# Two hybrid mixing layers, dense feed-forward block, top-two mixture of experts

A Trainium2 kernel in Tile, and a series of changes to it. Each change is traced through the code, then its result is given.

Weights reach the kernel through a Stream: `loads` fetches raw tiles by DMA, `split` turns each that has no `fn` into a high and a low F32R part (`wh`, `wl`), and `next` hands out the pairs first in, first out. TensorE forms most large products from three matmuls over high and low parts into PSUM banks of kinds "a", "d" and "t"; ScalarE and VectorE evacuate, normalise and split the results. `mixing` runs projections, rotary attention, a Fourier branch and a short convolution, then merges the three under sigmoid gates; `dense_ffn` and a routed expert stage follow. Small pieces of work are postponed with `defer`, `tick` and the `tail` list so that they fall between matmul groups. Tile supplies the semaphores and makes a tile's first write wait until the earlier owner of its slot or bytes is released.

## The inputs

The reference program's inputs, by name, type and shape:

~~~text
x: float32 [1, 256, 1024]
c: float32 [1, 1024]
ctx: float32 [1, 256, 1024]
c_ctx: float32 [1024]
w_mod: float32 [2, 1024, 6144]
b_mod: float32 [2, 6144]
g_pre_mix: float32 [2, 1024]
g_post_mix: float32 [2, 1024]
g_pre_ffn: float32 [2, 1024]
g_post_ffn: float32 [2, 1024]
w_in: float32 [2, 1024, 5888]
attn_sink: float32 [2, 8]
w_conv: float32 [2, 3, 512]
w_attn_o: float32 [2, 512, 1024]
w_fnet: float32 [2, 512, 1024]
w_conv_out: float32 [2, 512, 1024]
w_o: float32 [2, 1024, 1024]
w_ff_gate: float32 [1, 1024, 2816]
w_ff_up: float32 [1, 1024, 2816]
w_ff_down: float32 [1, 2816, 1024]
w_router: float32 [1, 1024, 8]
b_router: float32 [1, 8]
w_exp_gate: float32 [1, 8, 1024, 3584]
w_exp_up: float32 [1, 8, 1024, 3584]
w_exp_down: float32 [1, 8, 3584, 1024]
~~~

## The kernel

This version passes the check below. Parts that the changes do not touch are left out, as marked.

~~~python
from contextlib import ExitStack
from collections import deque
import concourse.bass as bass
import concourse.tile as tile
from concourse import mybir
from concourse._compat import with_exitstack
F32 = mybir.dt.float32
F32R = mybir.dt.float32r
BF16 = mybir.dt.bfloat16
I32 = mybir.dt.int32
AF = mybir.ActivationFunctionType
OP = mybir.AluOpType
AX = mybir.AxisListType
D = 1024
KD = 8
EPS = 1e-6
NE = 8
DFF = 2816
NFF = DFF // 128
DEX = 3584
NJ = DEX // 512
CAP = 128
Z_Q, Z_K, Z_V, Z_F, Z_CX, Z_CB, Z_CC, Z_G = 0, 4, 5, 6, 10, 14, 18, 22
FF_PARTS = (8, 8, 6)
SM = {}
# ... lines 26 to 29 left out
SM_W = _off
AHEAD = 3
class Stream:
    def __init__(self, nc, raws, hl_pool, shape, ahead):
        self.nc = nc
        self.raws = raws
        self.hl_pool = hl_pool
        self.shape = shape
        self.ahead = ahead
        self.items = []
        self.raw = {}
        self.hl = deque()
        self.i_dma = 0
        self.i_do = 0
        self.spare = []
    def add(self, ap, fn=None):
        self.items.append((ap, fn))
    def loads(self):
        while self.i_dma < len(self.items) and len(self.raw) < len(self.raws):
            pool = self.raws[self.i_dma % len(self.raws)]
            t = pool.tile(self.shape, F32, name="raw", tag="raw")
            self.nc.sync.dma_start(out=t, in_=self.items[self.i_dma][0])
            self.raw[self.i_dma] = t
            self.i_dma += 1
    def split(self, t):
        pool = self.spare.pop(0) if self.spare else self.hl_pool
        h = pool.tile(self.shape, F32R, name="wh", tag="wh")
        l = pool.tile(self.shape, F32R, name="wl", tag="wl")
        self.nc.scalar.copy(h, t)
        self.nc.vector.tensor_sub(l, t, h)
        return h, l
    def one(self):
        fn = self.items[self.i_do][1]
        t = self.raw.pop(self.i_do)
        self.i_do += 1
        if fn is None:
            self.hl.append(self.split(t))
        else:
            fn(t)
        self.loads()
        return fn is None
    def pump(self, n=None):
        n = self.ahead if n is None else n
        self.loads()
        while len(self.hl) < n and self.i_do < len(self.items):
            self.one()
    def next(self):
        if not self.hl:
            self.pump(1)
        u = self.hl.popleft()
        self.pump()
        return u
def together(*gens):
    gens = list(gens)
    while gens:
        for g in list(gens):
            if next(g, None) is None:
                gens.remove(g)
def run(gen):
    for _ in gen:
        pass
@with_exitstack
def hybrid_kernel(ctx: ExitStack, tc: tile.TileContext, a: dict, out: bass.AP):
    nc = tc.nc
    PSUM = bass.MemoryType.PSUM
    def pool(name, bufs=1, side=None, space=None):
        kw = {"side": side} if side else {}
        if space is not None:
            kw["space"] = space
        return tc.tile_pool(name=name, bufs=bufs, **kw)
# ... lines 100 to 107 left out
    def bank(kind="a"):
        p = {"a": ps_a, "d": ps_d, "t": ps_t}[kind]
        return p.tile([128, 512], F32, name="bk" + kind, tag="bk" + kind)
    sm = cst.tile([128, SM_W], F32)
    nc.sync.dma_start(out=sm, in_=a["small"])
    ident = cst.tile([128, 128], F32)
    nc.sync.dma_start(out=ident, in_=a["ident"])
    x0s = ctx.enter_context(ExitStack())
    def smv(nm_, pat=None, **kw):
        v = sm[:, SM[nm_][0]:SM[nm_][1]]
        return v.rearrange(pat, **kw) if pat else v
    bmod = smv("bmod", "p (l v k) -> p l v k", l=2, v=6)
    gcol = smv("g", "p (n l k) -> p n l k", n=4, l=2)
    wconv = smv("wconv", "p (l c j) -> p l c j", l=2, c=4)
    sink = smv("sink", "p (l h) -> p l h", l=2)
    ones = cst.tile([128, 128], F32)
    nc.vector.memset(ones, 1.0)
    sil = cst.tile([128, KD, 2], F32)
    nc.scalar.activation(out=sil, in_=smv("cc", "p (k s) -> p k s", s=2), func=AF.Silu)
    silr = mp.tile([128, 2, D], F32, name="silr")
    for s, nm in enumerate(("c", "cctx")):
        src = a[nm]
        nc.gpsimd.dma_start(out=silr[:, s], in_=bass.AP(tensor=src.tensor, offset=src.offset, ap=[[0, 128], [1, D]]))
    nc.scalar.activation(out=silr, in_=silr, func=AF.Silu)
    junk = mp.tile([128, D], F32, name="junk")
    modc = [cst.tile([128, 6, 2, KD], F32, name=f"modc{l}") for l in range(2)]
    Scol = {}
    Hcol = {}
    GG = {}
# ... lines 137 to 140 left out
    def mod_finish(l, v, ns, ks, src=None):
        d = modc[l][:, v, :ns, ks]
        n = ks.stop - ks.start
        nc.vector.tensor_add(d, d if src is None else src, bmod[:, l, v, None, ks].to_broadcast([128, ns, n]))
        gi = {1: 0, 2: 1, 4: 2, 5: 3}.get(v)
        if gi is not None:
            g = gcol[:, gi, l, None, ks].to_broadcast([128, ns, n])
            if v in (1, 4):
                nc.vector.scalar_tensor_tensor(d, d, 1.0, g, op0=OP.add, op1=OP.mult)
            else:
                nc.vector.tensor_mul(d, d, g)
    def mod_unit(l, v, m, ns, form):
        def go(t):
            for s in range(ns):
                nc.vector.scalar_tensor_tensor(junk, t, 1.0, silr[:, s], op0=OP.mult, op1=OP.mult,
                                               accum_out=modc[l][:, v, s, m:m + 1])
            if m == 7:
                mod_finish(l, v, ns, slice(0, 8))
                if form != "col":
                    mod_rows(l, v, ns, form)
        return go
    def mod_rows(l, v, ns, name):
        GG[l, v] = (mp if l == 0 else late[0]).tile([128, ns, D], F32, name=name, tag=name)
        def diag(s, c):
            dg = mp.tile([128, 4, 128], F32, name="dg", tag="dg")
            for j in range(4):
                k = 4 * c + j
                nc.scalar.activation(out=dg[:, j], in_=ident, func=AF.Copy, scale=modc[l][:, v, s, k:k + 1])
            def mm():
                p = bank("t")
                nc.tensor.matmul(p, lhsT=ones, rhs=dg.rearrange("p j c -> p (j c)"), start=True, stop=True)
                evac(GG[l, v][:, s, c * 512:c * 512 + 512], p)
            defer(1, mm)
        for i, (s, c) in enumerate([(s, c) for s in range(ns) for c in range(2)]):
            defer(1 + 2 * i, lambda s=s, c=c: diag(s, c))
    pend = []
    def defer(n, fn):
        pend.append([n, fn])
    def tick():
        due = []
        for e in pend:
            e[0] -= 1
            if e[0] <= 0:
                due.append(e)
        for e in due:
            pend.remove(e)
            e[1]()
    def flush():
        while pend:
            tick()
    flip = [0]
    def evac(o, i):
        flip[0] ^= 1
        if flip[0]:
            nc.scalar.copy(o, i)
        else:
            nc.vector.tensor_copy(o, i)
    def split_act(hd, ld, src):
        nc.scalar.copy(hd, src)
        nc.vector.tensor_sub(ld, src, hd)
    def rinv_of(sp, ss):
        r = sp.tile([128, 1], F32, name="rinv", tag="rinv", bufs=4)
        nc.vector.tensor_scalar(r, ss, 1.0 / D, EPS, op0=OP.mult, op1=OP.add)
        nc.scalar.activation(out=r, in_=r, func=AF.Sqrt)
        nc.vector.reciprocal(r, r)
        return r
    def pre_norm(sp, xt, keep=None):
        xn = sp.tile([128, D], F32, name="xn", tag="xn", bufs=2)
        ss = sp.tile([128, 1], F32, name="ss", tag="ss", bufs=4)
        nc.scalar.activation(out=xn, in_=xt, func=AF.Square, accum_out=ss)
        yield 1
        r = rinv_of(sp, ss)
        yield 1
        nc.scalar.activation(out=xn, in_=xt, func=AF.Copy, scale=r[:, 0:1])
        if keep is not None:
            keep.append(xn)
        yield 1
    def to_fm(sp, xn, t, S, Hc, hH, hL):
        s = t // 2
        y = sp.tile([128, KD, 128], F32, name="yfm", tag="yfm")
        ps = []
        for c in range(2):
            p = bank("t")
            for j in range(4):
                k = c * 4 + j
                nc.tensor.transpose(p[:, j * 128:(j + 1) * 128], xn[:, k * 128:(k + 1) * 128], ident)
            ps.append(p)
        yield 1
        for j in range(4):
            for c in range(2):
                k = c * 4 + j
                pj = ps[c][:, j * 128:(j + 1) * 128]
                if c == 0:
                    nc.vector.tensor_scalar(y[:, k], pj, S[:, s, k:k + 1], Hc[:, s, k:k + 1], op0=OP.mult, op1=OP.add)
                else:
                    nc.scalar.activation(out=y[:, k], in_=pj, func=AF.Identity, scale=S[:, s, k:k + 1],
                                         bias=Hc[:, s, k:k + 1])
            if j == 1:
                yield 1
        yield 1
        tok = slice(t * 128, t * 128 + 128)
        nc.scalar.copy(hH[:, :, tok], y)
        yield 1
        nc.vector.tensor_sub(hL[:, :, tok], y, hH[:, :, tok])
        yield 1
    def post_norm(sp, p0, p1, xt, gg):
        jk = sp.tile([128, 512], BF16, name="jk", tag="jk")
        ss = sp.tile([128, 2], F32, name="ss2", tag="ss2", bufs=4)
        nc.scalar.activation(out=jk, in_=p0, func=AF.Square, accum_out=ss[:, 0:1])
        nc.scalar.activation(out=jk, in_=p1, func=AF.Square, accum_out=ss[:, 1:2])
        yield 1
        s1 = sp.tile([128, 1], F32, name="ss", tag="ss", bufs=4)
        nc.vector.tensor_add(s1, ss[:, 0:1], ss[:, 1:2])
        r = rinv_of(sp, s1)
        yield 1
        for c, p in enumerate((p0, p1)):
            sl = slice(c * 512, c * 512 + 512)
            u = sp.tile([128, 512], F32, name="upd", tag="upd")
            nc.vector.scalar_tensor_tensor(u, p, r[:, 0:1], gg[:, sl], op0=OP.mult, op1=OP.mult)
            nc.vector.tensor_add(xt[:, sl], xt[:, sl], u)
            yield 1
    def both_norms(sp, p0, p1, xt, gg, keep):
        yield from post_norm(sp, p0, p1, xt, gg)
        yield from pre_norm(sp, xt, keep)
    dummy = cst.tile([128, 1], F32)
    nc.vector.memset(dummy, 1.0)
    def table(func):
        nc.scalar.activation(out=dummy, in_=dummy, func=func)
    def mm3(p, lh, ll, rh, rl, first, last):
        nc.tensor.matmul(p, lhsT=lh, rhs=rh, start=first, stop=False)
        nc.tensor.matmul(p, lhsT=lh, rhs=rl, start=False, stop=False)
        nc.tensor.matmul(p, lhsT=ll, rhs=rh, start=False, stop=last)
    def fm_tile(p, w, nk, XH, XL, tok, c0=0, width=128):
        wh, wl = (u[:, :nk * width].rearrange("p (k c) -> p k c", c=width) for u in w)
        for k in range(nk):
            mm3(p, wh[:, k, c0:c0 + 128], wl[:, k, c0:c0 + 128], XH[:, k, tok], XL[:, k, tok], k == 0, k == nk - 1)
# ... lines 277 to 279 left out
    def z_order(l):
        o = [Z_K, Z_V] + [Z_Q + j for j in range(4)]
        for c in range(4):
            o += [Z_CX + c, Z_CC + c, Z_CB + c]
        return o + [Z_F + g for g in range(4)]
    def mods(l, todo):
        return [(a["wmodc"][l, v * 8 + m], mod_unit(l, v, m, ns, form)) for v, ns, form in todo for m in range(8)]
    def weave(units, extra):
        n, m = len(units), len(extra)
        d = 0
        for i, u in enumerate(units):
            while d < m and d * n <= i * m:
                ws.add(*extra[d])
                d += 1
            ws.add(u)
        for e in extra[d:]:
            ws.add(*e)
    def layer_units(l):
        u = [a["win"][l, i] for i in z_order(l)]
        for mpair in range(4):
            u.append(a["wao"][l, mpair])
            u.append(a["wfn"][l, mpair])
            u.append(a["wco"][l, mpair])
            for m in (2 * mpair, 2 * mpair + 1):
                for b in range(3):
                    u.append(a["win"][l, Z_G + b * 8 + m])
        return u
    weave(layer_units(0), mods(0, [(2, 2, "gg"), (3, 2, "col"), (4, 2, "col")]))
    for i in range(8):
        ws.add(a["wo"][0, i])
    ff_units = []
    m0 = 0
    for n in FF_PARTS:
        for m in range(m0, m0 + n):
            ff_units += [a["wfg"][m], a["wfu"][m]]
        for m in range(m0, m0 + n):
            ff_units.append(a["wfd"][m])
        m0 += n
    weave(ff_units, mods(0, [(5, 2, "gg")]) + mods(1, [(0, 2, "col"), (1, 2, "col")]))
# ... lines 319 to 322 left out
    hH = hp.tile([128, KD, 512], F32R, name="hH", tag="hH")
    hL = hp.tile([128, KD, 512], F32R, name="hL", tag="hL")
    def load_x(xp0, xp1, q=None):
        x = [p.tile([128, D], F32, name=f"x{t}") for t, p in enumerate((xp0, xp0, xp1, xp1))]
        for t in range(4):
            src = a["x"] if t < 2 else a["ctx"]
            (q or nc.sync).dma_start(out=x[t], in_=src[(t % 2) * 128:(t % 2) * 128 + 128, :])
            yield x
    with ExitStack() as es:
# ... lines 332 to 336 left out
        def load_w0(n):
            for _ in range(n):
                i = len(w0)
                if i == len(units):
                    return
                k, v = units[i]
                t = w0p.tile([128, 1024], F32, name="w0", tag="w0")
                nc.sync.dma_start(out=t, in_=a["wmodk"][k] if v == 0 else a["wmodc"][0, KD + k])
                w0.append(t)
        lx = load_x(xp, xp)
        for t in range(4):
            x = next(lx)
            load_w0(2)
        p_first = bank("d")
        xT = sp.tile([128, KD, 512], F32, name="xT")
        n_done = 0
        def column(k):
            t, u = w0[2 * k], w0[2 * k + 1]
            tv = t.rearrange("p (k c) -> p k c", c=128)
            for kk in range(KD):
                nc.tensor.matmul(p_first[:, 2 * k:2 * k + 2], lhsT=tv[:, kk], rhs=sil[:, kk, :],
                                 start=(kk == 0), stop=(kk == KD - 1))
            for s in range(2):
                nc.vector.scalar_tensor_tensor(junk, u, 1.0, silr[:, s], op0=OP.mult, op1=OP.mult,
                                               accum_out=modc[0][:, 1, s, k:k + 1])
            mod_finish(0, 0, 2, slice(k, k + 1), src=p_first[:, 2 * k:2 * k + 2, None])
            mod_finish(0, 1, 2, slice(k, k + 1))
        def affine(k):
            for s in range(2):
                xv = xT[:, k, s * 256:(s + 1) * 256]
                nc.vector.tensor_scalar(xv, xv, Scol[0, 1][:, s, k:k + 1], Hcol[0, 1][:, s, k:k + 1],
                                        op0=OP.mult, op1=OP.add)
            split_act(hH[:, k], hL[:, k], xT[:, k])
        for t in range(4):
            keep = []
            run(pre_norm(sp, x[t], keep))
            column(t)
            load_w0(2)
# ... lines 375 to 387 left out
        ws.pump()
    tail = []
    def run_tail(n=1):
        for _ in range(n):
            if tail:
                tail.pop(0)()
    xres = [None]
    xps = ExitStack()
    def mixing(l, ntok):
# ... lines 397 to 399 left out
        order = z_order(l)
        bes = ExitStack()
        bp = bes.enter_context(pool(f"br{l}"))
        at = bp.tile([128, 4, ntok], F32, name="at")
        co = bp.tile([128, 4, ntok], F32, name="co")
        ses = ExitStack()
        sp = ses.enter_context(pool(f"at{l}"))
        qH = sp.tile([128, 4, ntok], F32R, name="qH")
        qL = sp.tile([128, 4, ntok], F32R, name="qL")
        kH = sp.tile([128, 512], F32R, name="kH")
        kL = sp.tile([128, 512], F32R, name="kL")
        vT = sp.tile([128, 4, 128], F32, name="vT")
        rot = sp.tile([128, 128], F32, name="rot")
        cs = sp.tile([128, 2, 256], F32, name="cs")
        maskb = sp.tile([128, 2, 128], F32, name="maskb")
        for nm, t in (("rot", rot), ("cs", cs), ("maskb", maskb)):
            nc.gpsimd.dma_start(out=t, in_=a[nm])
        def rope(dst):
            p = bank("t")
            nc.tensor.matmul(p[:, :256], lhsT=rot, rhs=dst, start=True, stop=True)
            t1 = sp.tile([128, 256], F32, name="rt", tag="rt", bufs=2)
            nc.vector.tensor_mul(t1, p[:, :256], cs[:, 1])
            nc.vector.tensor_mul(dst, dst, cs[:, 0])
            nc.vector.tensor_add(dst, dst, t1)
        cur = {}
        def conv(c, p):
            u = cur["cx"]
            nc.vector.tensor_mul(u, p, u)
            y = co[:, c]
            nc.vector.tensor_scalar(y, u, wconv[:, l, c, 1:2], None, op0=OP.mult)
            uv = u.rearrange("p (s n) -> p s n", n=256)
            yv = y.rearrange("p (s n) -> p s n", n=256)
            nc.vector.scalar_tensor_tensor(yv[:, :, 1:], uv[:, :, :255], wconv[:, l, c, 0:1], yv[:, :, 1:],
                                           op0=OP.mult, op1=OP.add)
            nc.vector.scalar_tensor_tensor(yv[:, :, :255], uv[:, :, 1:], wconv[:, l, c, 2:3], yv[:, :, :255],
                                           op0=OP.mult, op1=OP.add)
        def z_done(i, p):
            if i <= Z_V:
                n = ntok if i < Z_K else 512
                z = sp.tile([128, 512], F32, name="zt", tag="zt", bufs=2)
                nc.scalar.activation(out=z[:, :n], in_=p[:, :n], func=AF.Copy, scale=0.125 if i < Z_K else 1.0)
                def rest():
                    if i == Z_V:
                        p = bank("t")
                        for t in range(4):
                            nc.tensor.transpose(p[:, t * 128:(t + 1) * 128], z[:, t * 128:(t + 1) * 128], ident)
                        evac(vT, p.rearrange("p (t c) -> p t c", c=128))
                        return
                    rope(z[:, :256])
                    if i == Z_K:
                        split_act(kH, kL, z)
                    else:
                        split_act(qH[:, i], qL[:, i], z[:, :ntok])
                defer(1, rest)
            elif i < Z_CX:
                evac(fz[0][:, i - Z_F], p[:, :ntok])
            elif i < Z_CB:
                cx = sp.tile([128, ntok], F32, name="cx", tag="cx", bufs=2)
                nc.scalar.copy(cx, p[:, :ntok])
                cur["cx"] = cx
            elif i >= Z_CC:
                conv(i - Z_CC, p[:, :ntok])
            else:
                nc.vector.tensor_mul(co[:, i - Z_CB], co[:, i - Z_CB], p[:, :ntok])
        def z_tile(i, kind):
            p = bank(kind)
            n = 512 if i in (Z_K, Z_V) else ntok
            fm_tile(p[:, :n], ws.next(), KD, hH, hL, slice(0, n))
            z_done(i, p)
            tick()
        fz = [None]
        if last:
            st = [(i, bank("a"), ws.next()) for i in order[:2]]
            for i, p, w in st:
                fm_tile(p[:, :256], w, KD, hH, hL, slice(0, 256))
            ws.ahead = AHEAD
            for n, i in enumerate(order[2:6]):
                z_tile(i, "d")
                if n == 0:
                    run_tail()
# ... lines 480 to 483 left out
        else:
            for i in order[:6]:
                z_tile(i, "a")
        def attention():
            batches = [(0, 0), (0, 1)] + ([] if last else [(1, 0), (1, 1)])
            P = {}
            def geom(b):
                s, qt = b
                k0, nk = (0, 4) if s == 0 else (2, 2)
                return s, qt, k0, nk, slice(s * 256 + qt * 128, s * 256 + qt * 128 + 128)
            def scores(b, kv):
# ... lines 495 to 497 left out
                mx = sp.tile([128, 4], F32, name="mx", tag="mx", bufs=2)
                sl = []
                for j in range(4):
# ... lines 501 to 506 left out
                    nc.vector.reduce_max(out=mx[:, j:j + 1], in_=sc, axis=AX.X)
                    sl.append(sc)
                return sl, mx
            def soft(b, kv, st):
                s, qt, k0, nk, tk = geom(b)
                sl, mx = st
                sk = sink[:, l, kv * 4:kv * 4 + 4]
                nm = sp.tile([128, 4], F32, name="nm", tag="nm", bufs=2)
                den = sp.tile([128, 4], F32, name="den", tag="den", bufs=2)
                es_ = sp.tile([128, 4], F32, name="es", tag="es", bufs=2)
                nc.vector.tensor_tensor(mx, mx, sk, op=OP.max)
                nc.vector.tensor_scalar(nm, mx, -1.0, None, op0=OP.mult)
                nc.vector.tensor_add(es_, sk, nm)
                p = sp.tile([128, 4, 512], F32, name="P", tag="P", bufs=2)
# ... lines 521 to 530 left out
            def pv(b, o):
                s, qt, k0, nk, tk = geom(b)
                PT = {}
                def tr(kt):
                    for kv in range(2):
                        p = bank("t")
                        for j in range(4):
                            nc.tensor.transpose(p[:, j * 128:(j + 1) * 128], P[b, kv][:, j, kt * 128:(kt + 1) * 128],
                                                ident)
                        t = sp.tile([128, 512], F32, name="PT", tag="PT", bufs=4)
                        evac(t, p)
                        PT[kt, kv] = t
                def mm(kt):
                    for kv in range(2):
                        r = slice(kv * 64, kv * 64 + 64)
                        nc.tensor.matmul(o[r, :], lhsT=vT[:, k0 + kt, r], rhs=PT[kt, kv],
                                         start=(kt == 0), stop=(kt == nk - 1))
                tr(0)
                for kt in range(nk):
                    if kt + 1 < nk:
                        tr(kt + 1)
                    mm(kt)
                nc.scalar.copy(at[:, :, tk], o.rearrange("p (j t) -> p j t", t=128))
            st = scores(batches[0], 0)
            soft(batches[0], 0, st)
            yield
            for n, b in enumerate(batches):
                st = scores(b, 1)
                soft(b, 1, st)
                yield
                st = None
                if n + 1 < len(batches):
                    st = scores(batches[n + 1], 0)
                yield
                pv(b, bank("d"))
                if st is not None:
                    soft(batches[n + 1], 0, st)
                yield
        att = attention()
        nfill = order[6:18]
        steps = 3 * nt + 1
        done = 0
        flush()
        for n, i in enumerate(nfill):
            while done < steps and done * len(nfill) <= n * steps:
                next(att, None)
                done += 1
            z_tile(i, "d")
        for _ in att:
            pass
        flush()
        ses.close()
        es = ExitStack()
        brp = es.enter_context(pool(f"bs{l}", side="right"))
        sH = brp.tile([128, 3, 4, ntok], F32R, name="sH")
        sL = brp.tile([128, 3, 4, ntok], F32R, name="sL")
        atH, fnH, coH = (sH[:, i] for i in range(3))
        atL, fnL, coL = (sL[:, i] for i in range(3))
        with pool(f"ff{l}") as sp:
            fz[0] = sp.tile([128, 4, ntok], F32, name="fz")
            cdsd = sp.tile([128, 256], F32, name="cdsd")
            cnsn = sp.tile([128, 2, 2, 256], F32, name="cnsn")
            for nm, t in (("cdsd", cdsd), ("cnsn", cnsn)):
                nc.gpsimd.dma_start(out=t, in_=a[nm])
            for n, i in enumerate(order[18:]):
                z_tile(i, "d")
                for h in ((atH, atL, at), (coH, coL, co)):
                    split_act(h[0][:, n], h[1][:, n], h[2][:, n])
            A = {}
            def st1(g):
                A[g] = sp.tile([128, nt, 256], F32, name="fA", tag="fA", bufs=2)
                for t2 in range(nt // 2):
                    p = bank("t")
                    for t in range(2):
                        tt = 2 * t2 + t
                        nc.tensor.matmul(p[:, t * 256:(t + 1) * 256], lhsT=fz[0][:, g, tt * 128:(tt + 1) * 128],
                                         rhs=cdsd, start=True, stop=True)
                    evac(A[g][:, 2 * t2:2 * t2 + 2], p.rearrange("p (t c) -> p t c", c=256))
            def st2(g):
                p = bank("d")
                for s in range(ntok // 256):
                    o = p[:, s * 256:(s + 1) * 256]
                    for n2 in range(2):
                        for part in range(2):
                            nc.tensor.matmul(o, lhsT=A[g][:, 2 * s + n2, part * 128:(part + 1) * 128],
                                             rhs=cnsn[:, part, n2], start=(n2 == 0 and part == 0),
                                             stop=(n2 == 1 and part == 1))
                split_act(fnH[:, g], fnL[:, g], p[:, :ntok])
            st1(0)
            for g in range(4):
                if g + 1 < 4:
                    st1(g + 1)
                st2(g)
        bes.close()
        mes = ExitStack()
        mgp = mes.enter_context(pool(f"mg{l}"))
        mgH = mgp.tile([128, KD, ntok], F32R, name="mgH")
        mgL = mgp.tile([128, KD, ntok], F32R, name="mgL")
        allt = slice(0, ntok)
        with pool(f"gs{l}") as sp:
            for mpair in range(4):
                wb = [ws.next() for _ in range(3)]
                for mm in range(2):
                    m = 2 * mpair + mm
                    acc = sp.tile([128, ntok], F32, name="acc", tag="acc")
                    for b, (bH, bL) in enumerate(((atH, atL), (fnH, fnL), (coH, coL))):
                        pg = bank("a")[:, :ntok]
                        fm_tile(pg, ws.next(), KD, hH, hL, allt)
                        sg = sp.tile([128, ntok], F32, name="sg", tag="sg", bufs=2)
                        nc.scalar.activation(out=sg, in_=pg, func=AF.Sigmoid)
                        py = bank("d")[:, :ntok]
                        fm_tile(py, wb[b], 4, bH, bL, allt, c0=mm * 128, width=256)
                        if b == 0:
                            nc.vector.tensor_mul(acc, py, sg)
                        else:
                            nc.vector.tensor_mul(sg, py, sg)
                            nc.vector.tensor_add(acc, acc, sg)
                    split_act(mgH[:, m], mgL[:, m], acc)
                    tick()
        flush()
        es.close()
        if l == 0:
            xp0 = ctx.enter_context(pool("xr0", side="right"))
# ... lines 654 to 662 left out
        if l == 0:
            hH = hp.tile([128, KD, 512], F32R, name="hH", tag="hH")
            hL = hp.tile([128, KD, 512], F32R, name="hL", tag="hL")
        def wo_mm(p, w, u, t):
            wh, wl = (v.rearrange("p (k c) -> p k c", c=512) for v in w)
            tok = slice(t * 128, t * 128 + 128)
            for k2 in range(2):
                k = u * 2 + k2
                nc.tensor.matmul(p, lhsT=mgH[:, k, tok], rhs=wh[:, k2], start=(k == 0), stop=False)
                nc.tensor.matmul(p, lhsT=mgL[:, k, tok], rhs=wh[:, k2], start=False, stop=False)
                nc.tensor.matmul(p, lhsT=mgH[:, k, tok], rhs=wl[:, k2], start=False, stop=(k == 7))
        wc = []
        xns = []
        ws.ahead = 0
        table(AF.Sqrt)
        def fin(t):
            return both_norms(sp, pc[t][0], pc[t][1], xr[t], gg[:, t // 2], xns)
        def fm(t):
            return to_fm(sp, xns[t], t, Scol[0, 2], Hcol[0, 2], hH, hL)
        pc = {}
        for t in range(nt):
            pc[t] = [bank("da"[t % 2]) for _ in range(2)]
            for u in range(8):
                if t == 0:
                    wc.append(ws.next())
                wo_mm(pc[t][u // 4], wc[u], u % 4, t)
                if t == 1 and u == 0:
                    run(fin(0))
                if t >= 2 and u == 1:
                    together(fin(t - 1), fm(t - 2))
                if t == nt - 1 and u == 4:
                    ws.ahead = 2
                    ws.pump()
        if l == 0:
            tail.append(lambda: together(fin(3), fm(2)))
            def rest():
                run(fm(3))
                wes.close()
            tail.append(rest)
            xes.close()
            mes.close()
        else:
            run(post_norm(sp, pc[1][0], pc[1][1], xr[1], gg[:, 0]))
            xes.close()
            wes.close()
            mes.close()
    def dense_ffn():
# ... lines 710 to 712 left out
        with pool("ffn") as fp:
            f = fp.tile([128, 4, D], F32, name="f")
# ... lines 715 to 717 left out
            for part, n in enumerate(FF_PARTS):
                hdH = fp.tile([128, 8, 512], F32R, name="hdH", tag="hdH")
                hdL = fp.tile([128, 8, 512], F32R, name="hdL", tag="hdL")
                def hidden(i, pg, pu):
                    sg = fp.tile([128, 512], F32, name="fsg", tag="fsg", bufs=2)
                    nc.scalar.activation(out=sg, in_=pg, func=AF.Silu)
                    nc.vector.tensor_mul(sg, sg, pu)
                    split_act(hdH[:, i], hdL[:, i], sg)
                i = 0
                if part == 0:
                    ws.ahead = 1
                    st = []
                    for u in range(6):
                        if u >= 4:
                            ws.ahead = 0
                        st.append((bank("da"[u < 4]), ws.next()))
                        fm_tile(st[u][0][:, :256], st[u][1], KD, hH, hL, slice(0, 256))
                        if u == 1:
                            run_tail()
                    run_tail()
                    table(AF.Silu)
                    for u, (p, w) in enumerate(st):
                        fm_tile(p[:, 256:], w, KD, hH, hL, slice(256, 512))
                        if u % 2:
                            hidden(u // 2, st[u - 1][0], p)
                            ws.ahead = min(u // 2 + 1, AHEAD)
                            ws.pump()
                    i = 3
                while i < n:
                    pg, pu = bank("a"), bank("a")
                    fm_tile(pg, ws.next(), KD, hH, hL, slice(0, 512))
                    fm_tile(pu, ws.next(), KD, hH, hL, slice(0, 512))
                    hidden(i, pg, pu)
                    tick()
                    i += 1
                def down(p, w, i, t, c):
                    tok = slice(t * 128, t * 128 + 128)
                    sl = slice(c * 512, c * 512 + 512)
                    wh, wl = w
                    nc.tensor.matmul(p, lhsT=hdH[:, i, tok], rhs=wh[:, sl], start=(i == 0), stop=False)
                    nc.tensor.matmul(p, lhsT=hdL[:, i, tok], rhs=wh[:, sl], start=False, stop=False)
                    nc.tensor.matmul(p, lhsT=hdH[:, i, tok], rhs=wl[:, sl], start=False, stop=(i == n - 1))
                if part < 2:
                    pf = [[bank("a"), None] for _ in range(4)]
                    for t, kd in enumerate("ddtt"):
                        pf[t][1] = bank(kd)
                    for i in range(n):
                        w = ws.next()
                        for t in range(4):
                            for c in range(2):
# ... lines 768 to 777 left out
            hH = hp.tile([128, KD, 512], F32R, name="hH", tag="hH")
            hL = hp.tile([128, KD, 512], F32R, name="hL", tag="hL")
# ... lines 780 to 784 left out
            table(AF.Sqrt)
            def fin(t):
                return both_norms(sp, f[:, t, :512], f[:, t, 512:], xr[t], gg[:, t // 2], xns)
            def fm(t):
                return to_fm(sp, xns[t], t, Scol[1, 1], Hcol[1, 1], hH, hL)
            ws.ahead = 0
            for t in range(4):
                pt = [bank("d" if t == 2 else "a") for _ in range(2)]
                for i in range(n):
                    if t == 0:
                        wd.append(ws.next())
                    for c in range(2):
                        down(pt[c], wd[i], i, t, c)
                    if t >= 2 and i == 1:
                        together(fin(t - 1), fm(t - 2))
                if t == 3:
                    ws.ahead = 2
                    ws.pump()
                for c in range(2):
                    d = f[:, t, c * 512:c * 512 + 512]
                    nc.vector.tensor_add(d, pt[c], d)
                if t == 0:
                    run(fin(0))
            run(fin(3))
            hes.close()
            tail.append(lambda: run(fm(2)))
            def rest():
                run(fm(3))
                nes.close()
                xps.close()
                late[0] = ctx.enter_context(pool("late", side="right"))
            tail.append(rest)
    mixing(0, 512)
    dense_ffn()
    mixing(1, 256)
    xr = xres[0]
    dense.close()
    mo = ctx.enter_context(pool("mo"))
    rp = ctx.enter_context(pool("mraw", 5))
    mh = ctx.enter_context(pool("mhl", 3))
    iota = cst.tile([128, CAP], F32)
    nc.gpsimd.iota(iota, pattern=[[1, CAP]], base=0, channel_multiplier=0, allow_small_or_imprecise_dtypes=True)
    onesb = cst.tile([128, 128], BF16)
    nc.vector.memset(onesb, 1.0)
    trib = cst.tile([128, 128], BF16)
    nc.vector.memset(trib, 1.0)
    nc.gpsimd.affine_select(out=trib, in_=trib, pattern=[[1, 128]], compare_op=OP.is_gt, fill=0.0, base=0,
                            channel_multiplier=-1)
    h2H = mo.tile([128, 2, D], F32R, name="h2H")
    h2L = mo.tile([128, 2, D], F32R, name="h2L")
    f = mo.tile([128, 2, D], F32, name="fm")
    lg = mo.tile([128, 2, NE], F32, name="lg")
    gate = mo.tile([128, 2, NE], F32, name="gate")
    mask = mo.tile([128, 2, NE], F32, name="mask")
    maskh = mo.tile([128, 2, NE], BF16, name="maskh")
    rank = mo.tile([128, 2, NE], F32, name="rank")
    nc.vector.memset(f, 0.0)
    wr = smv("wr", "p (k e) -> p k e", e=NE)
    with pool("rt") as sp:
        for t in range(2):
            keep = []
            run(pre_norm(sp, xr[t], keep))
            xn = keep[0]
            nc.vector.tensor_mul(xn, xn, GG[1, 4][:, 0])
            nc.vector.tensor_add(xn, xn, GG[1, 3][:, 0])
            split_act(h2H[:, t], h2L[:, t], xn)
            hf = sp.tile([128, KD, 128], F32, name="hf", tag="hf")
# ... lines 852 to 861 left out
        def small(n, w=NE, dt=F32):
            return sp.tile([128, 2, w], dt, name=n)
# ... lines 864 to 866 left out
        for r in range(2):
            m = small(f"m{r}", 1)
            nc.vector.reduce_max(out=m, in_=lg, axis=AX.X)
            e = small(f"e{r}")
            nc.vector.tensor_tensor(e, lg, m.to_broadcast([128, 2, NE]), op=OP.is_equal)
            nc.vector.tensor_mul(e, e, erev)
            b = small(f"b{r}", 1)
            nc.vector.reduce_max(out=b, in_=e, axis=AX.X)
            nc.vector.tensor_tensor(e, e, b.to_broadcast([128, 2, NE]), op=OP.is_equal)
            mv.append(m)
            oh.append(e)
            if r == 0:
                nc.vector.scalar_tensor_tensor(lg, e, -3.0e38, lg, op0=OP.mult, op1=OP.add)
        dl = small("dl", 1)
        nc.vector.tensor_sub(dl, mv[1], mv[0])
        nc.scalar.activation(out=dl, in_=dl, func=AF.Exp)
        w1 = small("w1", 1)
        nc.vector.tensor_scalar(w1, dl, 1.0, None, op0=OP.add)
        nc.vector.reciprocal(w1, w1)
        nc.vector.tensor_mul(dl, dl, w1)
# ... lines 887 to 898 left out
        nc.vector.scalar_tensor_tensor(rank, p[:, :2 * NE].rearrange("p (t e) -> p t e", e=NE), 1.0, mask,
                                       op0=OP.add, op1=OP.mult)
        nc.vector.tensor_scalar(rank, rank, -1.0, None, op0=OP.add)
        cnt = mo.tile([128, NE + 1], I32, name="cnt")
        mxc = mo.tile([128, 1], F32, name="mxc")
# ... lines 904 to 906 left out
    def prep(e, base):
        P = mo.tile([128, 2, CAP], F32R, name="P1", tag="P1", bufs=2)
        rk = rank
        if base:
            rk = mo.tile([128, 2, NE], F32, name="rk2", tag="rk2")
            nc.vector.tensor_scalar(rk, rank, float(-base), None, op0=OP.add)
        for t in range(2):
            nc.vector.tensor_scalar(P[:, t], iota, rk[:, t, e:e + 1], None, op0=OP.is_equal)
        xH = mo.tile([128, KD, CAP], F32R, name="xeH", tag="xeH", bufs=2)
        xL = mo.tile([128, KD, CAP], F32R, name="xeL", tag="xeL", bufs=2)
# ... lines 917 to 925 left out
        PT = mo.tile([128, 256], F32R, name="PT1", tag="PT1", bufs=2)
# ... lines 927 to 933 left out
        gs = mo.tile([128, 1], F32, name="gs", tag="gs", bufs=2)
        nc.scalar.copy(gs, p[:, 256:257])
        return xH, xL, PT, gs
    def experts(stream, which, base):
        seq = [(e, j) for e in which for j in range(NJ)]
        for i, ej in enumerate(seq):
            for h in range(2):
                stream.add(a["weg"][ej[0], ej[1], h])
# ... lines 942 to 951 left out
        def combine(e, py, pr_):
            xH, xL, PT, gs = pr_
            yH = mo.tile([128, D], F32R, name="yH", tag="yH")
            yL = mo.tile([128, D], F32R, name="yL", tag="yL")
            for c in range(2):
                sl = slice(c * 512, c * 512 + 512)
                nc.scalar.activation(out=yH[:, sl], in_=py[c], func=AF.Copy, scale=gs[:, 0:1])
                nc.vector.scalar_tensor_tensor(yL[:, sl], py[c], gs[:, 0:1], yH[:, sl], op0=OP.mult, op1=OP.subtract)
            def late():
                for t in range(2):
                    for c in range(2):
                        sl = slice(c * 512, c * 512 + 512)
                        p = bank("t")
                        nc.tensor.matmul(p, lhsT=PT[:, t * 128:(t + 1) * 128], rhs=yH[:, sl], start=True, stop=False)
                        nc.tensor.matmul(p, lhsT=PT[:, t * 128:(t + 1) * 128], rhs=yL[:, sl], start=False, stop=True)
                        nc.vector.tensor_add(f[:, t, sl], p, f[:, t, sl])
            defer(2, late)
        def gemm_up(p, xH, xL):
            for h in range(2):
                wh, wl = (v.rearrange("p (k c) -> p k c", c=512) for v in stream.next())
                for k4 in range(4):
                    k = 4 * h + k4
                    nc.tensor.matmul(p, lhsT=xH[:, k], rhs=wh[:, k4], start=(k == 0), stop=False)
                    nc.tensor.matmul(p, lhsT=xL[:, k], rhs=wh[:, k4], start=False, stop=False)
                    nc.tensor.matmul(p, lhsT=xH[:, k], rhs=wl[:, k4], start=False, stop=(k == KD - 1))
        prev = None
        def transposes(pv):
            hid = pv["hid"]
            p = bank("t")
            for kk in range(4):
                nc.tensor.transpose(p[:, kk * 128:(kk + 1) * 128], hid[:, kk * 128:(kk + 1) * 128], ident)
            hH_ = mo.tile([128, 4, 128], F32R, name="htH", tag="htH", bufs=2)
            hL_ = mo.tile([128, 4, 128], F32R, name="htL", tag="htL", bufs=2)
            split_act(hH_, hL_, p.rearrange("p (k c) -> p k c", c=128))
            pv["hT"] = (hH_, hL_)
# ... lines 987 to 1005 left out
        for n, e in enumerate(which):
            for j in range(NJ):
# ... lines 1008 to 1013 left out
                sg = mo.tile([128, 512], F32, name="esg", tag="esg", bufs=2)
                nc.scalar.activation(out=sg, in_=pg, func=AF.Silu)
                hid = mo.tile([128, 512], F32, name="ehid", tag="ehid", bufs=2)
# ... lines 1017 to 1038 left out
def _layout(inputs):
# ... lines 1040 to 1043 left out
    def cols(w, width, kn):
        K, N = w.shape[-2:]
        lead = w.shape[:-2]
        w = w.reshape(*lead, kn, 128, N // width, width)
        n = len(lead)
        w = w.transpose(*range(n), n + 2, n + 1, n, n + 3)
        return c(w.reshape(*lead, N // width, 128, kn * width))
# ... lines 1051 to 1075 left out
    def put(n, v):
        sm[:, SM[n][0]:SM[n][1]] = v.reshape(128, -1)
# ... lines 1078 to 1112 left out
def kernel(**inputs):
# ... lines 1114 to 1120 left out
    for name, v in arrays.items():
        feed["in_" + name] = v
        args[name] = nc.dram_tensor("in_" + name, v.shape, mybir.dt.from_np(v.dtype), kind="ExternalInput").ap()
    out = nc.dram_tensor("out_0", (256, 1024), F32, kind="ExternalOutput").ap()
# ... lines 1125 to 1129 left out
~~~

## The check

Each version is built for the chip and then run in the instruction-level simulator with its race detector on. The run must end, and the outputs must be finite and agree with the reference within bounds. A version can fail by a data race (a PSUM bank conflict among them), a semaphore race, a deadlock, NaN or inf, wrong values, a read of memory that it has not written, or a refusal by the build. The simulator fills memory that was never written with NaN and refuses most reads of bytes that still belong to an earlier tile. Tile gives a tile its slot at its first write; tiles of one tag take their slots in the order in which the code first writes them, while other ready work may be reordered; a deadlock over slots is found when the kernel is built.

## Change 1, to the kernel above

~~~diff
--- before.py
+++ after.py
@@ -417,7 +417,7 @@
         def rope(dst):
             p = bank("t")
             nc.tensor.matmul(p[:, :256], lhsT=rot, rhs=dst, start=True, stop=True)
-            t1 = sp.tile([128, 256], F32, name="rt", tag="rt", bufs=2)
+            t1 = sp.tile([128, 256], F32, name="rt", tag="rt")
             nc.vector.tensor_mul(t1, p[:, :256], cs[:, 1])
             nc.vector.tensor_mul(dst, dst, cs[:, 0])
             nc.vector.tensor_add(dst, dst, t1)
@@ -627,9 +627,10 @@
         mgH = mgp.tile([128, KD, ntok], F32R, name="mgH")
         mgL = mgp.tile([128, KD, ntok], F32R, name="mgL")
         allt = slice(0, ntok)
+        ws.ahead = 2
         with pool(f"gs{l}") as sp:
             for mpair in range(4):
-                wb = [ws.next() for _ in range(3)]
+                wb = []
                 for mm in range(2):
                     m = 2 * mpair + mm
                     acc = sp.tile([128, ntok], F32, name="acc", tag="acc")
@@ -638,6 +639,8 @@
                         fm_tile(pg, ws.next(), KD, hH, hL, allt)
                         sg = sp.tile([128, ntok], F32, name="sg", tag="sg", bufs=2)
                         nc.scalar.activation(out=sg, in_=pg, func=AF.Sigmoid)
+                        if mm == 0:
+                            wb.append(ws.next())
                         py = bank("d")[:, :ntok]
                         fm_tile(py, wb[b], 4, bH, bL, allt, c0=mm * 128, width=256)
                         if b == 0:
~~~

The change gives the rt tag of rope one buffer, sets ws.ahead to 2 before the merge loop, and fetches each wb entry after its first gate tile instead of fetching three up front. Two things are to be checked: whether the order of ws.next() calls in that loop matches the order in layer_units, and whether the wh and wl slots cover the held wb entries plus prefetch.

For each `mpair` the unchanged `layer_units` appends nine units: `wao`, `wfn`, `wco`, the gates b = 0, 1, 2 of the even m, then the three gates of the odd m. `next` returns `self.hl.popleft()`, so a caller receives whatever stands first. The changed loop also makes nine calls per `mpair`, but at `mm == 0` they alternate gate, `wb`, gate, `wb`, gate, `wb`.

Pairing the two lists, the first gate tile gets `wao` and `wb[0]` gets `wfn`; the second gate tile gets `wco` and `wb[1]` gets gate 0; the third gate tile gets gate 1 and `wb[2]` gets gate 2. A gate is viewed as 8 x 128 and a branch unit as 4 x 256, both 1024 columns, so no shape objects. At `mm == 1` the gates are right but `wb` is still wrong. Nine against nine realigns the stream, and every `mpair` of both layers repeats the permutation.

On slots, three `wb` pairs, one gate pair and a prefetch of two make six pairs. A shortage of slots can delay a write or deadlock the build; it does not change which unit is popped. `mgH` and `mgL` are built from the wrong weights.

Verdict: it gives wrong values.

Result: the version gave wrong values.

~~~text
output 0 (1, 256, 1024): relative error 5.990e-01 (under 2e-2 is asked for); farthest at (0, 104, 928): 2.874258279800415 for -2.91943359375
~~~

## Change 2, to the kernel above

~~~diff
--- before.py
+++ after.py
@@ -417,7 +417,7 @@
         def rope(dst):
             p = bank("t")
             nc.tensor.matmul(p[:, :256], lhsT=rot, rhs=dst, start=True, stop=True)
-            t1 = sp.tile([128, 256], F32, name="rt", tag="rt", bufs=2)
+            t1 = sp.tile([128, 256], F32, name="rt", tag="rt")
             nc.vector.tensor_mul(t1, p[:, :256], cs[:, 1])
             nc.vector.tensor_mul(dst, dst, cs[:, 0])
             nc.vector.tensor_add(dst, dst, t1)
~~~

The change removes bufs=2 from the rt tag in rope, so that successive t1 tiles take the pool's default of one buffer. Two things are to be checked: whether every read of one t1 is issued before the next rope call first writes the rt slot, and whether the wait for that slot forms no cycle with the zt tiles and the bank("t") tiles.

In `rope`, `t1` is written by `nc.vector.tensor_mul(t1, p[:, :256], cs[:, 1])` and read once, by `nc.vector.tensor_add(dst, dst, t1)`. There are five calls per layer, for `Z_K` and the four `Z_Q` tiles. Each call comes from a `rest`, and its whole body is written before another `rest` starts. The only read of one `t1` therefore precedes the first write of the next in the code, and Tile holds that write until the earlier tile is released.

The new wait runs from a later rope's first `tensor_mul` to the previous rope's `tensor_add`. That add needs its own `t1`, its own `dst` and `cs`; its bank was already consumed by its own `tensor_mul`. A later rope may hold a `bank("t")` slot while it waits, but the add it waits for needs no bank. It needs no later `zt` tile either: its `dst` is a `z` already filled. The diff moves no first write of `zt` or of a bank, so the added wait points back to earlier code and closes no circle. The pool shrinks by 256 x 4 = 1024 bytes per partition.

Verdict: it passes the check.

Result: the version passed the check.

## Change 3, on top of change 2

~~~diff
--- before.py
+++ after.py
@@ -297,12 +297,11 @@
     def layer_units(l):
         u = [a["win"][l, i] for i in z_order(l)]
         for mpair in range(4):
-            u.append(a["wao"][l, mpair])
-            u.append(a["wfn"][l, mpair])
-            u.append(a["wco"][l, mpair])
             for m in (2 * mpair, 2 * mpair + 1):
-                for b in range(3):
+                for b, w in enumerate(("wao", "wfn", "wco")):
                     u.append(a["win"][l, Z_G + b * 8 + m])
+                    if m % 2 == 0:
+                        u.append(a[w][l, mpair])
         return u
     weave(layer_units(0), mods(0, [(2, 2, "gg"), (3, 2, "col"), (4, 2, "col")]))
     for i in range(8):
@@ -409,6 +408,8 @@
         kH = sp.tile([128, 512], F32R, name="kH")
         kL = sp.tile([128, 512], F32R, name="kL")
         vT = sp.tile([128, 4, 128], F32, name="vT")
+        nsk = sp.tile([128, 8], F32, name="nsk")
+        nc.vector.tensor_scalar(nsk, sink[:, l], -1.0, None, op0=OP.mult)
         rot = sp.tile([128, 128], F32, name="rot")
         cs = sp.tile([128, 2, 256], F32, name="cs")
         maskb = sp.tile([128, 2, 128], F32, name="maskb")
~~~

The change reorders layer_units so that each wao, wfn and wco unit follows a gate unit of the even m, and adds a tile nsk holding the negated sink of the layer. Two things are to be checked: whether nsk fits in the at pool and matches sink[:, l] in shape, and whether the ws.next() calls of the merge loop take units in the order that layer_units now adds them.

`nsk` is `[128, 8]` F32, 32 bytes per partition. `soft` slices `sink[:, l, kv * 4:kv * 4 + 4]` for kv 0 and 1, which makes eight columns, the width of `nsk`. The version it starts from keeps one `rt` buffer where the kernel above keeps two, which left 1024 bytes per partition in the same pool. The tile fits, and its write on VectorE reads the loaded `sm`.

Per `mpair` the stream now holds gate 0, `wao`, gate 1, `wfn`, gate 2, `wco` for the even m, then three gates for the odd m. The merge loop still opens with `wb = [ws.next() for _ in range(3)]`, which pops gate 0, `wao` and gate 1. At `mm == 0` the three gate tiles then pop `wfn`, gate 2 and `wco`.

So `wb[0]` multiplies the attention branch by a gate's weights, `wb[1]` applies `wao` to the Fourier branch, and at `mm == 0` two of the three sigmoids see branch weights. Every unit has 1024 columns, so nothing is refused. Nine pops against nine units realign the stream, and each `mpair` of both layers merges with the wrong weights.

Verdict: it gives wrong values.

Result: the version gave wrong values.

~~~text
output 0 (1, 256, 1024): relative error 5.999e-01 (under 2e-2 is asked for); farthest at (0, 129, 412): 4.6990132331848145 for -1.0402750968933105
~~~
